# A change to a kernel

A Trainium2 kernel in raw Bass. Each change is traced through the code before it is run; then its result is given, and at the end why.

## The inputs

From the reference program:

~~~python
D_MODEL = 1024
BATCH = 1
SEQ = 512
DEPTH = 1
CHUNK = 64
Q_BLOCK = 128
ROPE_THETA = 500000.0
EPS = 1e-6
NEG = -1e30
MLA_HEADS = 8
MLA_Q_LORA = 384
MLA_KV_LORA = 256
MLA_NOPE = 64
MLA_ROPE = 32
MLA_V = 64
DSA_HEADS = 8
DSA_HEAD_DIM = 64
DSA_ROT = DSA_HEAD_DIM // 4
IDX_HEADS = 8
IDX_DIM = 64
IDX_ROT = IDX_DIM // 4
DSA_TOPK_MAX = 256
N_GROUPS = 8
EXPERTS_PER_GROUP = 4
N_EXPERTS = N_GROUPS * EXPERTS_PER_GROUP
EXPERT_FF = 256
TOPK_IN_GROUP = 2
IN_SIZES = (
    MLA_Q_LORA,
    MLA_KV_LORA,
    MLA_ROPE,
    DSA_HEADS * DSA_HEAD_DIM,
    DSA_HEADS * DSA_HEAD_DIM,
    DSA_HEADS * DSA_HEAD_DIM,
    IDX_HEADS * IDX_DIM,
    IDX_DIM,
    IDX_HEADS,
    D_MODEL,
    D_MODEL,
)
IN_WIDTH = sum(IN_SIZES)
N_META = 16
CONV_WIDTH = D_MODEL
CONV_KERNEL = 31
RWKV_HEAD = 64
RWKV_HEADS = D_MODEL // RWKV_HEAD
RWKV_WIDTH = RWKV_HEADS * RWKV_HEAD
DECAY_LORA = 64
ICLR_LORA = 64
GATE_LORA = 160
D_FF = 2816
FFN_KERNEL = 3
ALPHA = (2.0 * DEPTH) ** 0.25
def setup_inputs(seed=0):
    out = dict(first_inputs(seed))
    for name, value in second_inputs(seed + 1).items():
        if name != "x":
            out[name + "_2"] = value
    return out
def setup_inputs(seed=0):
    import zlib
    import numpy as np
    out = dict(_drawn_inputs(seed))
    spreads = {}
    factors = {'mla_q_norm_g': 2.944, 'b_router_group': 2.857, 'b_router_expert': 3.609}
    for name, (base, spread) in spreads.items():
        noise = np.random.default_rng([zlib.crc32(name.encode()), seed]).standard_normal(out[name].shape)
        drawn = base * np.exp(spread * noise) if base else spread * noise
        out[name] = __import__('jax').numpy.asarray(drawn.astype(out[name].dtype))
    for name, factor in factors.items():
        out[name] = (out[name] * factor).astype(out[name].dtype)
    return out
~~~

## The kernel

This version passes the check below. Parts that the changes do not touch are left out, as marked.

~~~python
import itertools
from contextlib import ExitStack
import numpy as np
import concourse.bass as bass
from concourse import mybir
F32 = mybir.dt.float32
F32R = mybir.dt.float32r
ALU = mybir.AluOpType
ACT = mybir.ActivationFunctionType
AX = mybir.AxisListType.X
P = 128
D = 1024
KD = D // P
T1 = 512
META = 16
T2 = T1 + META
T3 = T1 + 4
O3 = T2 - T3
# ... lines 19 to 23 left out
HEADS = 8
NOPE, ROPE_D = 64, 32
HD = 64
# ... lines 27 to 30 left out
D_FF = 2816
NF = D_FF // P
ALPHA = 2.0 ** 0.25
RH = 16
CH = 64
# ... lines 36 to 43 left out
SLAB0, _n = {}, 0
for _name, _c in SLAB_COUNTS:
    SLAB0[_name] = _n
# ... lines 47 to 78 left out
EPS_RMS, EPS_LN, EPS_GN = 0, 1, 2
# ... lines 80 to 129 left out
    kt, nt = -(-k // P), -(-n // width)
# ... lines 131 to 167 left out
    up = blocks(a["ffn_up_2"][0])
# ... lines 169 to 204 left out
def halves(t):
    return [(0, t)] if t <= 512 else [(0, t // 2), (t // 2, t)]
def fold(ap, t):
    return ap.rearrange("p (h w) -> p h w", h=len(halves(t)))
def program(nc, x_t, slabs, moe_slabs, params_d, router_bias, const0, const1, const2, meta_rows, final_row, out):
    top = ExitStack()
    with top:
        count = [0]
        first_sems = []
        def sem(name, first=None):
            count[0] += 1
            if first is None:
                return top.enter_context(nc.semaphore(name))
            first_sems.append(nc.alloc_semaphore(name=name))
            return first_sems[-1]
        def sbt(ctx, name, shape, dt=F32):
            return ctx.enter_context(nc.sbuf_tensor(name, shape, dt))
# ... lines 222 to 228 left out
        acc = [top.enter_context(nc.psum_tensor(f"acc{j}", [P, 2, 512], F32)) for j in range(4)]
# ... lines 230 to 235 left out
        def link(e, eng, ins):
            c = chains[e]
            c[1] += 1
            ins.then_inc(c[0], 1)
            eng.wait_ge(c[0], c[1])
        def k0(name, n=P, at=0):
            return c0[:, C0[name] + at:C0[name] + at + n]
        def pcol(name, k, rows=P):
            return par[0:rows, PCOL[name] + k:PCOL[name] + k + 1]
        def A(j, t, rows=P, r0=0):
            n = len(halves(t))
            return acc[j][r0:r0 + rows, 0:n, 0:t // n]
        issued, used = [0], [0]
        freed_by = {}
# ... lines 250 to 253 left out
        def load_slabs(sp, name=None):
# ... lines 255 to 259 left out
            for n in range(issued[0], stop):
                if n - RING in split_rank:
                    sp.wait_ge(lo_made, split_rank[n - RING] + 1)
                elif n >= RING:
                    sp.wait_ge(*freed_by[n - RING])
# ... lines 265 to 269 left out
        x_hi, x_lo, x_count = sem("x_hi_made"), sem("x_lo_made"), [0]
        x_scaled, x_full, fin_count = sem("x_scaled"), sem("x_full"), [0]
        split_rank = {}
        for name, cnt in SLAB_COUNTS:
            if name not in ("w_uq", "w_uk", "w_uv", "wa_up", "g_up"):
                for i in range(cnt):
                    split_rank[SLAB0[name] + i] = len(split_rank)
        in_split = list(split_rank)
        def slab_range(*names):
# ... lines 279 to 290 stand in the diff
            def act(self, act, n):
                if self.first is None:
                    self.first = self.next = n
                if n < self.next:
                    return
                self.next = n + 1
                slab_wait(act, n)
                before = split_rank[n] - self.depth
                if before >= split_rank[self.first]:
                    act.wait_ge(*freed_by[in_split[before]])
                nc.scalar.activation(self.hi[split_rank[n] % self.depth][:, :], ring[n % RING][:, :], ACT.Copy).then_inc(hi_made, 1)
            def pool(self, pool, n):
                if self.next_low is not None and n < self.next_low:
                    return
                self.next_low = n + 1
                pool.wait_ge(hi_made, split_rank[n] + 1)
                at = split_rank[n] % self.depth
                nc.gpsimd.tensor_tensor(self.lo[at][:, :], ring[n % RING][:, :], self.hi[at][:, :].bitcast(F32),
                                        ALU.subtract).then_inc(lo_made, 1)
            def begin(self, act, names, *operands):
                n = slab_range(*names)[0]
                self.act(act, n)
                x = operands[0]
                x.act(act, 0, x.kt // 2)
                self.act(act, n + 1)
                x.act(act, x.kt // 2, x.kt)
                for x in operands[1:]:
                    x.act(act)
# ... lines 319 to 325 left out
            def wait(self, pe, n):
                pe.wait_ge(lo_made, split_rank[n] + 1)
                return self.hi[split_rank[n] % self.depth], self.lo[split_rank[n] % self.depth]
        class Operand:
            def __init__(self, ctx, tag, kt, t, hi=None, lo=None):
                self.kt = kt
                self.hi, self.lo = (x if x is not None else sbt(ctx, f"{tag}_x{n}", [P, kt, t], F32R)
                                    for n, x in (("hi", hi), ("lo", lo)))
            def start(self, x, finish=None):
                self.x, self.base, self.finish = x, x_count[0], finish
                x_count[0] += self.kt
                if finish:
                    self.fin = fin_count[0]
                    fin_count[0] += self.kt
            def act(self, act, first=0, end=None):
                for k in range(first, end or self.kt):
                    if not self.finish:
                        nc.scalar.activation(self.hi[:, k, :], self.x(k), ACT.Copy).then_inc(x_hi, 1)
                        continue
                    scaling, func, gain, bias = self.finish
                    act.wait_ge(x_scaled, self.fin + k + 1)
                    if func is None:
                        nc.scalar.activation(self.hi[:, k, :], self.x(k), ACT.Copy).then_inc(x_hi, 1)
                        act.sem_inc(x_full, 1)
# ... lines 350 to 361 stand in the diff
                    if self.finish:
                        self.finish[0](k).then_inc(x_scaled, 1)
                        if k:
                            low(k - 1)
                    else:
                        low(k)
                if self.finish:
                    low(self.kt - 1)
            def wait(self, pe, k):
                pe.wait_ge(x_lo, self.base + k + 1)
        class Split:
            def __init__(self, hi, lo):
                self.hi, self.lo = hi, lo
            def wait(self, pe, k):
                pass
        class Tiles:
            def __init__(self, tiles):
                self.tiles = tiles
# ... lines 380 to 383 left out
        def tile_loop(act, w, stages, each, ahead=2, until=None):
            need = [t for name, kt, nt in stages for t in schedule(name, kt, nt)][:until]
            done = 0
            for i in range(len(need)):
                while done < min(i + ahead + 1, len(need)):
                    for n in need[done]:
                        w.act(act, n)
# ... lines 391 to 399 stand in the diff
                if isinstance(freed, list):
                    if first + i >= slots:
                        pe.wait_ge(freed[(first + i) % slots], (first + i) // slots)
                elif prior and i < slots:
                    pe.wait_ge(prior[0], prior[1] - slots + i + 1)
                elif first + i >= slots:
                    pe.wait_ge(freed, first + i - slots + 1)
                for k in range(kt):
# ... lines 408 to 410 left out
                    n, at = SLAB0[name] + b // 8, b % 8 * P
# ... lines 412 to 415 left out
                    else:
                        if b % 8 == 0:
                            hi, lo = w.wait(pe, n)
                        if i == 0:
                            x.wait(pe, k)
# ... lines 421 to 437 left out
        def normalize(tag, src, dst, kt, t, mean, gain, bias=None, eps=EPS_RMS, func=None, sent=None, left=None, enter=None, split=None):
            centre = bias is not None
            summed, centred, squared, sq_used, rooted, scaled = norm_sems
# ... lines 441 to 444 left out
            with ExitStack() as ctx:
# ... lines 446 to 448 left out
                with block() as b:
# ... lines 450 to 475 left out
                    def _(act):
# ... lines 477 to 491 left out
                        nc.scalar.activation(fold(std[:, :], t), A(1, t), ACT.Sqrt,
                                             bias=k0("eps", 1, eps)).then_inc(rooted, 1)
                        if split and enter:
                            split[0].act(act, split[0].ahead(split[1])[1])
                        if centre and not left:
                            for k in range(kt):
                                wait(act, scaled, k + 1)
                                ins = nc.scalar.activation(dst(k), dst(k), func or ACT.Identity, scale=gain(k),
                                                           bias=bias(k))
# ... lines 501 to 503 left out
                    def _(dve):
                        if centre:
                            wait(dve, summed, 1)
                            for k in range(kt):
                                nc.vector.tensor_tensor(fold(dst(k), t), fold(src(k), t), A(0, t),
                                                        ALU.subtract).then_inc(centred, 1)
                        wait(dve, rooted, 1)
# ... lines 511 to 513 left out
                        elif centre:
                            wait(dve, centred, kt)
                            wait(dve, squared, kt)
                            for k in range(kt):
                                nc.vector.tensor_tensor(dst(k), dst(k), rstd[:, :], ALU.mult).then_inc(scaled, 1)
                        else:
                            for k in range(kt):
                                nc.vector.scalar_tensor_tensor(out=dst(k), in0=src(k), scalar=gain(k),
                                                               in1=rstd[:, :], op0=ALU.mult, op1=ALU.mult)
                    if sent:
                        @b.sync
                        def _(sp):
                            done, stored, to = sent
                            for k in range(kt):
# ... lines 528 to 533 stand in the diff
        def first_block(first, xt):
            with ExitStack() as c1x:
                c1_at = -(-nc.sbuf_base // 32) * 32
                c1 = sbt(c1x, "c1", [P, N1])
                def k1(name, n=P, at=0):
                    return c1[:, C1[name] + at:C1[name] + at + n]
# ... lines 540 to 550 left out
                def arrived(eng, k):
                    if k == 0:
                        eng.wait_ge(c0_here, 16)
                    eng.wait_ge(x_here[k], 16)
                c1_here = sem("c1_here", True)
                with ExitStack() as mix:
# ... lines 557 to 559 left out
                    normalize("mix", lambda k: xt[:, k, :], lambda k: h[:, k, :], KD, T1, k0("mean1024"),
                              None, left=mix_rstd, enter=(load, arrived), split=(in_w, "c_q"))
# ... lines 562 to 571 left out
        def enter_second(x1, gain, xm, h, c2, turned, w, at):
# ... lines 573 to 575 left out
            added, gained, squared, centred, eased, rooted, normed = (sem("ent_" + n) for n in (
# ... lines 577 to 614 left out
                            mm = nc.tensor.transpose(bank(k)[:, t * P:(t + 1) * P], y[t][:, k * P:(k + 1) * P], k0("ident"))
# ... lines 616 to 677 left out
        def attention_part(att, mix, xt, h, k1, mix_rstd, c1_here, in_ctx, w, tables_at):
# ... lines 679 to 704 left out
            FIRST_ROPE, KR = 5, 10
# ... lines 706 to 885 left out
            up_ready, up_out, va_ready = sem("up_ready", True), sem("up_out", True), sem("va_ready", True)
# ... lines 887 to 949 left out
                        nc.tensor.matmul(acc[1][64:96, 1, :], k0("mean1024", 32), sq[k % 4][:, :], start=(k == 0),
                                         stop=(k == KD - 1)).then_inc(tallied, 1)
# ... lines 952 to 956 left out
                    pe_tiles(pe, w, "w_out", KD, KD, yx, T1, xo_ready, xo_out, then=behind, prior=(oy_out, 16))
# ... lines 958 to 979 left out
                    tile_loop(act, w, [("w_out", KD, 8)], take)
# ... lines 981 to 1076 left out
                    def low(p):
                        o = pairs[p][0][4]
                        dve.wait_ge(o_hi, p + 1)
                        nc.vector.tensor_tensor(to(p, o.lo), obank(p), to(p, o.hi).bitcast(F32), ALU.subtract).then_inc(o_lo, 1)
# ... lines 1081 to 1158 left out
                        mm = nc.tensor.transpose(by_token[:, tok, :], lgt[:, tok * P:(tok + 1) * P], k0("ident")[0:96, 0:96])
# ... lines 1160 to 1171 left out
                            nc.tensor.matmul(acc[3][:, 1, 8 * tok:8 * tok + 8], k1("before" if t == tok else "ones"),
                                             hot[:, t, :], start=(t == 0), stop=(t == tok))
# ... lines 1174 to 1271 left out
        def experts(mx, xt, x1, h, k1, for_seam):
# ... lines 1273 to 1277 left out
            AHEAD, RAW = MOE_AHEAD, MOE_RAW
# ... lines 1279 to 1343 left out
                            mm = nc.tensor.transpose(bank(5 + k // 4)[:, k % 4 * P:k % 4 * P + P], rows[:, k * P:(k + 1) * P], k0("ident"))
# ... lines 1345 to 1366 left out
                                mm = nc.tensor.transpose(bank(4)[:, f * P:(f + 1) * P], hid[e % 2][:, f * P:(f + 1) * P], k0("ident"))
# ... lines 1368 to 1542 left out
                    pool.sem_inc(y_free, 1)
                    fetch(0)
                    groups(pool, body)
        def second_block(pool_of_h, r_at, spare_at, h, c2, wa, enter):
# ... lines 1547 to 1554 stand in the diff
            here = lambda: -(-nc.sbuf_base // 32) * 32
            k_at = here()
            k = sbt(rx, "rw_k", [P, KD, T2])
            v_at = here()
            v = sbt(rx, "rw_v", [P, KD, T2])
            last_y = sem("last_y_stored")
            with ExitStack() as wx:
                with ExitStack() as cx:
                    cp = sbt(cx, "cp", [P, KD, TAPS - 1 + T2])
                    cv_at = here()
                    cv = sbt(cx, "cv", [P, KD, T2])
                    w = Weights(cx, "h", 3)
                    enter(w, k_at)
                    wc = wx.enter_context(nc.sbuf_tensor("rw_wc", [P, KD, 8], F32, side="right"))
                    a = wx.enter_context(nc.sbuf_tensor("rw_a", [P, KD, T2], F32, side="right"))
                    a_at = nc.sbuf_top
                    convolution_and_keys(cx, w, cp, cv, cv_at, v_at, a_at, wa, xg, h, r, k, v, a, wc, k2, last_y)
                recurrence(r, k, v, h, a, a, wc, k2, kk_r, last_y)
                with ExitStack() as mx:
# ... lines 1574 to 1580 stand in the diff
            count = dict(SLAB_COUNTS)
            at_tile = dict(zip(names, itertools.accumulate([0] + [count[n] for n in names])))
            MIX, KEY, VAL, GATE, OUT = (at_tile[n] for n in ("rw_r", "rw_k", "rw_v", "gate_a", "conv_out"))
            N_MIX = GATE - MIX
            mixed_in = ([r[:, i, :] for i in range(8)] + [k[:, i, :] for i in range(8)] + [v[:, i, :] for i in range(8)]
                        + [wa[:, :]] + [xg[:, i, :] for i in range(2)])
            ready, freed = sem("cv_ready"), [sem("cv_freed_even"), sem("cv_freed_odd")]
            slot = lambda i: A(i % 2, T2)
            free = lambda ins, i: ins.then_inc(freed[i % 2], 1)
            wait_free = lambda eng, i: eng.wait_ge(freed[i % 2], i // 2 + 1)
            wait_ready = lambda eng, i: eng.wait_ge(ready, i + 1)
# ... lines 1592 to 1594 left out
            s_made, summed, centred, squared, q_made, sq_summed, cv_rooted = (sem("cv_" + n) for n in (
# ... lines 1596 to 1598 left out
            tanhed, up_here, up_ready, up_read = sem("tanhed"), sem("wu_here"), sem("wu_ready"), sem("wu_read")
            ksq_made, ksq_used, rooted, bounded, inverted, owned = (sem("kk_" + n) for n in ("sq", "summed", "root", "bounded", "inverted", "owned"))
# ... lines 1601 to 1610 left out
            hi_at = -(-nc.sbuf_base // 32) * 32
            with ExitStack() as nx, block() as b:
                hx = Operand(nx, "h", KD, T2, lo=nc.alloc_sbuf_tensor_at("h_xlo", [P, KD, T2], F32R, offset=a_at))
                hx.start(lambda q: h[:, q, :])
                over = lambda n, i: nc.alloc_sbuf_tensor_at(n, [P, T2], F32, offset=hi_at + 4 * T2 * i)
# ... lines 1616 to 1619 left out
                late = sbt(nx, "late", [P, 3, T2])
# ... lines 1621 to 1921 left out
                    nc.gpsimd.tensor_copy(own[:, :, :], k0("ident")[0:16, 0:16].unsqueeze(2).to_broadcast([16, 16, 64])).then_inc(owned, 1)
# ... lines 1923 to 1960 left out
        def recurrence(r, k, v, kk, a, o, wc, k2, kk_r, last_y):
# ... lines 1962 to 1971 left out
            X_, M_, MT_, BACK = 0, 2, 4, 6
# ... lines 1973 to 2065 left out
            with ExitStack() as nx, block() as b:
# ... lines 2067 to 2090 left out
                JOINT = (X_, BACK)
                OUT = (BACK + 1, BACK)
                KEYED = (X_, M_)
# ... lines 2094 to 2101 left out
                    def items(ti):
                        for q in range(8):
                            for c, (c0_, cn) in enumerate(tiles[ti][2]):
                                yield q, c, c0_, cn
# ... lines 2106 to 2604 left out
        def group_norm_and_gate(xt, r, k, v, o, xg, k2, h, w):
# ... lines 2606 to 2609 left out
            with ExitStack() as nx, block() as b:
# ... lines 2611 to 2660 left out
                def _(act):
# ... lines 2662 to 2672 left out
                    for i in range(8):
                        act.wait_ge(scaled, i + 1)
                        nc.scalar.activation(o[:, i, O3:], o[:, i, O3:], ACT.Identity, scale=pcol("lnx_g", i),
                                             bias=pcol("lnx_b", i)).then_inc(shifted, 1)
                @b.vector
                def _(dve):
                    tt = nc.vector.tensor_tensor
# ... lines 2680 to 2687 left out
                    for i in range(8):
# ... lines 2689 to 2695 left out
                        tt(fold(v[:, i, O3:], T3), fold(v[:, i, O3:], T3), A(3, T3), ALU.mult).then_inc(bonus_read, 1)
                    dve.wait_ge(rooted, 1)
                    nc.vector.reciprocal(root[:, :], root[:, :]).then_inc(inverted, 1)
                    for i in range(8):
                        dve.wait_ge(spread, i + 1)
                        tt(fold(o[:, i, O3:], T3), fold(o[:, i, O3:], T3), A(i % 2, T3), ALU.mult).then_inc(scaled, 1)
# ... lines 2702 to 2706 left out
                def _(pool):
                    nc.gpsimd.tensor_copy(own[:, :, :], k0("ident")[0:16, 0:16].unsqueeze(2).to_broadcast([16, 16, 64])).then_inc(owned, 1)
                    w.pool(pool, w.ahead("gate_b")[0])
                    for i in range(8):
# ... lines 2711 to 2713 left out
                        nc.gpsimd.tensor_tensor(o[:, i, O3:], o[:, i, O3:], v[:, i, O3:], ALU.add).then_inc(added, 1)
                    pool.wait_ge(added, 8)
                @b.sync
                def _(sp):
                    h_back = sem("gn_h_back")
# ... lines 2719 to 2725 stand in the diff
            names = ["gate_b", "rw_out", "w_o2"]
            with ExitStack() as px, block() as b:
                hx, ox = Operand(px, "mg", KD, T3), Operand(px, "rwo", KD, T3)
                yx = Operand(px, "wo2", KD, T3, hi=hx.hi, lo=hx.lo)
                hx.start(lambda q: h[:, q, O3:])
# ... lines 2731 to 2736 stand in the diff
                    for name in names:
                        load_slabs(sp, name)
                    sp.wait_ge(back, 16)
                @b.tensor
# ... lines 2741 to 2747 stand in the diff
                    def take(i):
                        if i < 8:
                            act.wait_ge(g_ready, i + 1)
                            nc.scalar.activation(fold(gb[:, i, O3:], T3), A(i % 4, T3), ACT.Sigmoid,
                                                 bias=pcol("b_gate", 8 + i)).then_inc(g_out, 1)
                            ox.act(act, i, i + 1)
                        elif i < 16:
# ... lines 2755 to 2761 stand in the diff
                    ox.dve(dve)
                    for i in range(8):
                        dve.wait_ge(o_ready, i + 1)
                        dve.wait_ge(g_out, 8)
                        nc.vector.tensor_tensor(fold(gb[:, i, O3:], T3), fold(gb[:, i, O3:], T3), A(i % 4, T3),
                                                ALU.mult).then_inc(o_out, 1)
                        if i:
                            yx.low(dve, i - 1)
                    yx.low(dve, 7)
# ... lines 2771 to 2777 stand in the diff
                        w.pool(pool, n)
                    pool.wait_ge(back, 16)
                    for i in range(8):
                        pool.wait_ge(o_out, i + 1)
                        nc.gpsimd.tensor_tensor(y[:, i, O3:], y[:, i, O3:], gb[:, i, O3:], ALU.add).then_inc(y_done, 1)
# ... lines 2783 to 2826 stand in the diff
                            g = t[(2 * f + 1) % 4]
                            nc.scalar.activation(g[:, :], g[:, :], ACT.Silu).then_inc(silued, 1)
                        def round_hid(f):
                            act.wait_ge(hid_made, f + 1)
                            dx.act(act, f, f + 1)
                        def take(i):
                            act.wait_ge(up_ready, i + 1)
                            if i >= 4:
                                act.wait_ge(tapped, i - 3)
                            nc.scalar.activation(fold(up[i % 4][:, 2:2 + T3], T3), A(i % 4, T3), ACT.Copy).then_inc(up_read, 1)
# ... lines 2837 to 2842 left out
                        tile_loop(act, w, [("ffn_up", KD, 2 * NF)], take)
                        for f in range(EARLY, NF):
                            if f == NF - 4:
                                silu(NF - 1)
                                wd.act(act, down[2])
# ... lines 2848 to 2856 stand in the diff
                        for i in range(2 * NF):
                            f = i // 2 + NF * (i % 2)
                            tap = lambda j: par[:, o_w + 3 * f + j:o_w + 3 * f + j + 1]
                            d = t[i % 4][:, :]
                            dve.wait_ge(up_read, i + 1)
# ... lines 2862 to 2868 left out
                            if i % 2 and 0 <= i // 2 - 4 < EARLY:
                                dx.low(dve, i // 2 - 4)
                        for f in range(EARLY, NF):
                            dx.low(dve, f)
# ... lines 2873 to 2884 stand in the diff
                            if f >= NF - 2:
                                wd.pool(pool, down[f - NF + 2])
                            pool.wait_ge(silued, f + 1)
# ... lines 2888 to 2899 stand in the diff
                x1, gain, xm = first_block(first, xt)
                x2r_at = -(-nc.sbuf_base // 32) * 32
                x2r = sbt(second, "x2r", [P, 2, KD, T2])
                spare_at = [-(-nc.sbuf_base // 32) * 32]
# ... lines 2904 to 2906 left out
                wa = sbt(second, "wa", [P, T2])
                def enter(w, at):
# ... lines 2909 to 2924 left out
~~~

## The check

Each version is built for the chip and then run in the instruction-level simulator with its race detector on. The run must end, and the outputs must be finite and agree with the reference within bounds. A version can fail by a data race, a semaphore race, a deadlock, NaN or inf, wrong values, a read of memory that it has not written, or a refusal by the build. The simulator fills memory that was never written with NaN and refuses most reads of bytes that still belong to an earlier tile. The race detector takes semaphore waits and drains, with what follows from them, as order. Queue order serves between TensorE's matmuls and transposes, except in the row-tile case below; on another engine it does not order a compute instruction's write after an earlier compute instruction's read, whatever the distance. It also counts as data races, when nothing orders them, two engines on one PSUM bank and 32-partition quadrant, reads included; two matmuls from different row tiles of one tiling mode into one bank and quadrant; and two Pool instructions in which different Q7 cores both read or both write the same 16 partitions, the cores being counted from each operand's start partition. A wait on an engine's compute instruction covers its earlier compute instructions. Most reads of SBUF or PSUM bytes last written under another tensor's name are refused, padding included.

## Change 1, to the kernel above

~~~diff
--- before.py
+++ after.py
@@ -279,12 +279,13 @@
             table = dict(SLAB_COUNTS)
             return [SLAB0[m] + i for m in names for i in range(table[m])]
         class Weights:
-            def __init__(self, ctx, tag, depth=3, hi_at=None, side="left"):
+            def __init__(self, ctx, tag, depth=3, hi_at=None, side="left", lo_at=None):
                 self.depth = depth
                 own = lambda n: ctx.enter_context(nc.sbuf_tensor(f"{tag}_{n}", [P, 1024], F32R, side=side))
                 self.hi = [own(f"whi{i}") if hi_at is None else
                            nc.alloc_sbuf_tensor_at(f"{tag}_whi{i}", [P, 1024], F32R, offset=hi_at + 4096 * i) for i in range(depth)]
-                self.lo = [own(f"wlo{i}") for i in range(depth)]
+                self.lo = [own(f"wlo{i}") if lo_at is None else
+                           nc.alloc_sbuf_tensor_at(f"{tag}_wlo{i}", [P, 1024], F32R, offset=lo_at + 4096 * i) for i in range(depth)]
                 self.first = self.next_low = None
             def ahead(self, name):
                 return slab_range(name)[:2]
@@ -350,12 +351,12 @@
                     else:
                         nc.scalar.activation(self.hi[:, k, :], self.x(k), func, scale=gain(k), bias=bias(k)).then_inc(x_hi, 1)
                         nc.scalar.activation(self.x(k), self.x(k), func, scale=gain(k), bias=bias(k)).then_inc(x_full, 1)
-            def low(self, dve, k):
-                dve.wait_ge(x_hi, self.base + k + 1)
+            def low(self, eng, k, tensor_tensor=None):
+                eng.wait_ge(x_hi, self.base + k + 1)
                 if self.finish:
-                    dve.wait_ge(x_full, self.fin + k + 1)
-                nc.vector.tensor_tensor(self.lo[:, k, :], self.x(k), self.hi[:, k, :].bitcast(F32),
-                                        ALU.subtract).then_inc(x_lo, 1)
+                    eng.wait_ge(x_full, self.fin + k + 1)
+                (tensor_tensor or nc.vector.tensor_tensor)(self.lo[:, k, :], self.x(k), self.hi[:, k, :].bitcast(F32),
+                                                           ALU.subtract).then_inc(x_lo, 1)
             def dve(self, dve):
                 low = lambda k: self.low(dve, k)
                 for k in range(self.kt):
@@ -391,9 +392,22 @@
                     done += 1
                 if each:
                     each(i)
-        def pe_tiles(pe, w, name, kt, nt, x, t, ready, freed, rows=P, first=0, slots=4, then=None, ahead=None, mid=None, prior=None):
+        def pe_tiles(pe, w, name, kt, nt, x, t, ready, freed, rows=P, first=0, slots=4, then=None, ahead=None, mid=None, prior=None, lead=0):
             n_blocks = nt * kt
-            for i in range(nt):
+            if lead:
+                assert kt == 8 and lead <= w.depth and not first
+                sets = [w.wait(pe, SLAB0[name] + i) for i in range(lead)]
+                for k in range(kt):
+                    x.wait(pe, k)
+                    for i, (hi, lo) in enumerate(sets):
+                        for s, (t0, t1) in enumerate(halves(t)):
+                            for m, (wp, xp) in enumerate([(hi, x.hi), (hi, x.lo), (lo, x.hi)]):
+                                mm = nc.tensor.matmul(acc[i][0:rows, s, 0:t1 - t0], wp[:, k * P:k * P + rows], xp[:, k, t0:t1],
+                                                      start=(k == 0 and m == 0), stop=(k == kt - 1 and m == 2))
+                        if k == kt - 1:
+                            mm.then_inc(ready, 1)
+                            freed_by[SLAB0[name] + i] = (ready, i + 1)
+            for i in range(lead, nt):
                 j = (first + i) % slots
                 if ahead:
                     ahead(first + i)
@@ -528,6 +542,134 @@
                                 sp.wait_ge(done, k + 1)
                                 sp.dma_start(to[:, k, :], dst(k)).then_inc(stored, 16)
                             sp.wait_ge(stored, 16 * kt)
+        RUNNING = {"summed": 1, "guessed": 1, "centred": 8, "squared": 8, "s_done": 1, "q_used": 7, "totalled": 2, "noted": 1,
+                   "mean_diag": 1, "mean_out": 1, "var_made": 1, "rooted": 1, "rstd_diag": 1, "rstd_out": 1, "met": 8}
+        running = {}
+        rounds = [0]
+        class RunningNorm:
+            def __init__(self, tag, ctx, x, t, eps, tiles):
+                self.x, self.t, self.eps = x, t, eps
+                self.S, self.Q, self.sq, self.diag = tiles[0], tiles[1], tiles[2:6], tiles[6:8]
+                self.per = -(-(t // len(halves(t))) // P)
+                self.W = t // len(halves(t)) // self.per
+                self.n = self.per * len(halves(t))
+                self.small = [sbt(ctx, f"{tag}_small{i}", [P, self.n]) for i in range(6)]
+                if not running:
+                    running.update((name, sem("run_" + name)) for name in RUNNING)
+                self.base = {name: n * rounds[0] for name, n in RUNNING.items()}
+                rounds[0] += 1
+            def wait(self, eng, name, n):
+                eng.wait_ge(running[name], self.base[name] + n)
+            def off(self, c):
+                return c // self.per, c % self.per * self.W
+            def chunk(self, c):
+                return slice(c * self.W, (c + 1) * self.W)
+            def pe_guess(self, pe):
+                self.wait(pe, "summed", 1)
+                for s, (lo, hi) in enumerate(halves(self.t)):
+                    mm = nc.tensor.matmul(acc[3][:, s, 0:hi - lo], k0("mean1024"), self.S[:, lo:hi], start=True, stop=True)
+                mm.then_inc(running["guessed"], 1)
+            def pe_total(self, bank, left, first):
+                for c in range(self.n):
+                    mm = nc.tensor.matmul(acc[0][0:self.W, bank, c:c + 1], left[:, self.chunk(c)], k0("mean1024", 1),
+                                          start=first and c == 0, stop=not first and c == self.n - 1)
+                return mm
+            def pe_spread(self, j, diag):
+                for c in range(self.n):
+                    s, at = self.off(c)
+                    mm = nc.tensor.matmul(acc[j][:, s, at:at + self.W], k0("mean1024")[0:self.W, :],
+                                          diag[0:self.W, self.chunk(c)], start=True, stop=True)
+                return mm
+            def pe_end(self, pe):
+                self.wait(pe, "s_done", 1)
+                self.pe_total(0, self.S, True)
+                self.wait(pe, "q_used", 7)
+                self.pe_total(1, self.Q, True)
+                self.wait(pe, "centred", 8)
+                self.pe_total(0, self.x(7), False).then_inc(running["totalled"], 1)
+                self.wait(pe, "squared", 8)
+                self.pe_total(1, self.sq[3], False).then_inc(running["totalled"], 1)
+                self.wait(pe, "mean_diag", 1)
+                self.pe_spread(3, self.diag[0]).then_inc(running["mean_out"], 1)
+                self.wait(pe, "rstd_diag", 1)
+                self.pe_spread(2, self.diag[1]).then_inc(running["rstd_out"], 1)
+            def dve_tile(self, dve, i, evicted):
+                tt, stt = nc.vector.tensor_tensor, nc.vector.scalar_tensor_tensor
+                x, t, S, Q, sq = self.x, self.t, self.S, self.Q, self.sq
+                def centre(k):
+                    stt(out=fold(x(k), t), in0=A(3, t), scalar=-4.0, in1=fold(x(k), t), op0=ALU.mult,
+                        op1=ALU.add).then_inc(running["centred"], 1)
+                def add(k):
+                    self.wait(dve, "centred", k + 1)
+                    link("dve", dve, tt(S, S, x(k), ALU.add))
+                if i == 1:
+                    dve.wait_ge(evicted, 2)
+                    tt(S, x(0), x(1), ALU.add).then_inc(running["summed"], 1)
+                if i == 3:
+                    dve.wait_ge(evicted, 4)
+                    self.wait(dve, "summed", 1)
+                    self.wait(dve, "guessed", 1)
+                    for k in range(4):
+                        centre(k)
+                    link("dve", dve, stt(out=fold(S, t), in0=A(3, t), scalar=-8.0, in1=fold(S, t), op0=ALU.mult, op1=ALU.add))
+                    add(2)
+                    add(3)
+                if i >= 4:
+                    dve.wait_ge(evicted, i + 1)
+                    centre(i)
+                if i == 4:
+                    add(4)
+                    self.wait(dve, "squared", 2)
+                    tt(Q, sq[0], sq[1], ALU.add).then_inc(running["q_used"], 2)
+                for k in {4: (2, 3), 5: (4,), 6: (5, 6)}.get(i, ()):
+                    if k == 4:
+                        add(5)
+                    if k == 5:
+                        self.wait(dve, "centred", 7)
+                        tt(S, S, x(6), ALU.add).then_inc(running["s_done"], 1)
+                    self.wait(dve, "squared", k + 1)
+                    self.wait(dve, "q_used", k)
+                    tt(Q, Q, sq[k % 4], ALU.add).then_inc(running["q_used"], 1)
+            def dve_end(self, dve):
+                tt, ts, W, n = nc.vector.tensor_tensor, nc.vector.tensor_scalar, self.W, self.n
+                mean, mm, var, std, rstd = (x[0:W, 0:n] for x in self.small[0:5])
+                def diagonal(to, col):
+                    for c in range(n):
+                        ins = ts(to[0:W, self.chunk(c)], k0("ident")[0:W, 0:W], col[:, c:c + 1], float(D), ALU.mult, ALU.mult)
+                    return ins
+                self.wait(dve, "totalled", 1)
+                nc.vector.tensor_copy(mean, acc[0][0:W, 0, 0:n]).then_inc(running["noted"], 1)
+                self.wait(dve, "noted", 1)
+                link("dve", dve, tt(mm, mean, mean, ALU.mult))
+                diagonal(self.diag[0], mean).then_inc(running["mean_diag"], 1)
+                self.wait(dve, "totalled", 2)
+                tt(var, acc[0][0:W, 1, 0:n], mm, ALU.subtract).then_inc(running["var_made"], 1)
+                self.wait(dve, "rooted", 1)
+                link("dve", dve, nc.vector.reciprocal(rstd, std))
+                diagonal(self.diag[1], rstd).then_inc(running["rstd_diag"], 1)
+                for k in range(2):
+                    self.dve_mean(dve, k)
+            def dve_mean(self, dve, k):
+                self.wait(dve, "mean_out", 1)
+                nc.vector.tensor_tensor(fold(self.x(k), self.t), fold(self.x(k), self.t), A(3, self.t),
+                                        ALU.subtract).then_inc(running["met"], 1)
+            def dve_scale(self, dve, k):
+                self.wait(dve, "rstd_out", 1)
+                self.wait(dve, "met", k + 1)
+                return nc.vector.tensor_tensor(fold(self.x(k), self.t), fold(self.x(k), self.t), A(2, self.t), ALU.mult)
+            def act_table(self, act):
+                nc.scalar.activation(self.small[5][:, 0:1], k0("eps", 1, self.eps), ACT.Sqrt)
+            def act_tile(self, act, i):
+                for k in range(4) if i == 3 else range(i, i + 1) if i > 3 else ():
+                    self.wait(act, "centred", k + 1)
+                    if k >= 4:
+                        self.wait(act, "q_used", k - 3)
+                    nc.scalar.activation(self.sq[k % 4], self.x(k), ACT.Square).then_inc(running["squared"], 1)
+            def act_end(self, act):
+                W, n = self.W, self.n
+                self.wait(act, "var_made", 1)
+                nc.scalar.activation(self.small[3][0:W, 0:n], self.small[2][0:W, 0:n], ACT.Sqrt,
+                                     bias=k0("eps", 1, self.eps)[0:W, :]).then_inc(running["rooted"], 1)
         loaded, h_turned = sem("inputs_loaded"), sem("h_turned")
         gain_in, meta_in = sem("ent_gain_in"), sem("ent_meta_in")
         v_back = [sem("v_back_first"), sem("v_back_rest")]
@@ -1547,8 +1689,8 @@
             def k2(name, n=CH, at=0):
                 return c2[:, C2[name] + at:C2[name] + at + n]
             with ExitStack() as rx:
-                mixers(rx, pool_of_h, h, k2, wa, enter)
-            ffn(h, r_at, spare_at)
+                ln1, fw, fw_at = mixers(rx, pool_of_h, h, k2, wa, enter)
+            ffn(h, r_at, spare_at, ln1, fw, fw_at)
         def mixers(rx, pool_of_h, h, k2, wa, enter):
             xg = sbt(rx, "xg", [P, 2, T2])
             kk_r, r = pool_of_h[:, :, :, :].rearrange("p s k t -> p s (k t)"), pool_of_h[:, 1, :, :]
@@ -1574,7 +1716,11 @@
                     w = Weights(mx, "mg")
                     with ExitStack() as gx:
                         group_norm_and_gate(sbt(gx, "gn_scratch", [P, KD, T1]), r, k, v, a, xg, k2, h, w)
-                    merge(h, r, k, a, w)
+                    assert v_at % 32 == 0 and v_at - k_at == 4 * KD * T2
+                    fw_at = v_at - 8192
+                    fw = Weights(None, "ff", 3, fw_at, lo_at=fw_at + 12288)
+                    ln1 = merge(h, r, k, a, w, fw)
+            return ln1, fw, fw_at
         def convolution_and_keys(cx, w, cp, cv, cv_at, v_at, a_at, wa, xg, h, r, k, v, a, wc, k2, last_y):
             kk = h
             names = ["conv_in", "rw_r", "rw_k", "rw_v", "rw_wa", "rw_g", "gate_a", "conv_out"]
@@ -2719,7 +2865,7 @@
                     sp.dma_start(h[:, :, :], h_d).then_inc(h_back, 16)
                     load_slabs(sp, "g_up")
                     sp.wait_ge(h_back, 16)
-        def merge(h, y, gb, o, w):
+        def merge(h, y, gb, o, w, fw):
             back = sem("unspilled")
             g_ready, g_out, o_ready, o_out, y_done = (sem("mg_" + n) for n in ("g_ready", "g_out", "o_ready", "o_out", "y_done"))
             w_ready, w_out = sem("mg_w_ready"), sem("mg_w_out")
@@ -2731,6 +2877,8 @@
                 ox.start(lambda q: o[:, q, O3:])
                 yx.start(lambda q: y[:, q, O3:])
                 parts = slab_range(*names)
+                ln = RunningNorm("ln1", px, lambda q: h[:, q, O3:], T3, EPS_LN, [o[:, q, O3:] for q in range(8)])
+                to_ffn = slab_range("ffn_up")[:3]
                 @b.sync
                 def _(sp):
                     sp.dma_start(y[:, :, :], y_d).then_inc(back, 16)
@@ -2741,7 +2889,9 @@
                 def _(pe):
                     pe_tiles(pe, w, "gate_b", KD, 8, hx, T3, g_ready, g_out)
                     pe_tiles(pe, w, "rw_out", KD, 8, ox, T3, o_ready, o_out, prior=(g_out, 8))
-                    pe_tiles(pe, w, "w_o2", KD, 8, yx, T3, w_ready, w_out, prior=(o_out, 8))
+                    pe_tiles(pe, w, "w_o2", KD, 8, yx, T3, w_ready, w_out, slots=3, prior=(o_out, 8),
+                             then=lambda i: ln.pe_guess(pe) if i == 2 else None)
+                    ln.pe_end(pe)
                 @b.scalar
                 def _(act):
                     w.begin(act, ["gate_b"], hx)
@@ -2755,7 +2905,14 @@
                             act.wait_ge(y_done, i - 7)
                             act.wait_ge(g_ready, 8)
                             yx.act(act, i - 8, i - 7)
+                        else:
+                            if i == 16:
+                                ln.act_table(act)
+                            for n in {22: to_ffn[:1], 23: to_ffn[1:]}.get(i, ()):
+                                fw.act(act, n)
+                            ln.act_tile(act, i - 16)
                     tile_loop(act, w, [(name, KD, 8) for name in names], take)
+                    ln.act_end(act)
                 @b.vector
                 def _(dve):
                     hx.dve(dve)
@@ -2771,7 +2928,9 @@
                     for i in range(8):
                         dve.wait_ge(w_ready, i + 1)
                         nc.vector.scalar_tensor_tensor(out=fold(h[:, i, O3:], T3), in0=fold(h[:, i, O3:], T3), scalar=ALPHA,
-                                                       in1=A(i % 4, T3), op0=ALU.mult, op1=ALU.add).then_inc(w_out, 1)
+                                                       in1=A(i % 3, T3), op0=ALU.mult, op1=ALU.add).then_inc(w_out, 1)
+                        ln.dve_tile(dve, i, w_out)
+                    ln.dve_end(dve)
                 @b.gpsimd
                 def _(pool):
                     for n in parts[:11]:
@@ -2783,44 +2942,54 @@
                         w.pool(pool, parts[11 + i])
                     for n in parts[19:]:
                         w.pool(pool, n)
-        def ffn(h, free_at, spare_at):
+                    for n in to_ffn:
+                        fw.pool(pool, n)
+            return ln
+        def ffn(h, free_at, spare_at, ln1, w, w_at):
             up_ready, up_read, tapped, silued, hid_made = (sem("ff_" + n) for n in ("up_ready", "up_read", "tapped", "silued", "hid"))
             dn_ready, dn_out, stored = sem("ff_dn_ready"), sem("ff_dn_out"), sem("out_stored")
             with ExitStack() as fx:
+                low_at = -(-nc.sbuf_base // 32) * 32
+                low = sbt(fx, "ff_low", [P, (w_at + 24576 - low_at) // 4])
+                assert low_at < w_at and nc.sbuf_base >= w_at + 24576
                 hid = sbt(fx, "ff_hid", [P, NF, T3])
                 ht = lambda q: h[:, q, O3:]
-                ln1_rstd = sbt(fx, "ln1_rstd", [P, T3])
                 wd = Weights(fx, "fd", 2, free_at)
                 EARLY = 8
-                spare = [free_at + 2 * 4096 + 4 * T1 * i for i in range(4)] + spare_at
+                spare = [free_at + 2 * 4096 + 4 * T1 * i for i in range(4)] + spare_at + [
+                    low_at + 4 * T1 * i for i in range((w_at - low_at) // (4 * T1))]
                 early = [(f"fd_x{n}{f}", f + (n == "lo") * EARLY) for n in ("hi", "lo") for f in range(EARLY)]
                 early = [nc.alloc_sbuf_tensor_at(name, [P, T1], F32R, offset=spare[i]) if i < len(spare) else sbt(fx, name, [P, T1], F32R)
                          for name, i in early]
                 fd_hi, fd_lo = early[:EARLY], early[EARLY:]
                 up_at = -(-nc.sbuf_base // 32) * 32
-                w = Weights(fx, "ff")
-                normalize("ln1", ht, ht, KD, T3, k0("mean1024"), None, True, EPS_LN, left=ln1_rstd, split=(w, "ffn_up"))
                 with ExitStack() as ux, block() as b:
                     hx = Operand(ux, "ff", KD, T3)
-                    assert nc.sbuf_base >= up_at + 4 * T1 * 2 * (NF - EARLY)
+                    late = [w_at + 4 * T1 * i for i in range(12)] + [up_at + 4 * T1 * i for i in range(16)]
+                    assert len(late) == 2 * (NF - EARLY) and nc.sbuf_base >= late[-1] + 4 * T1
                     up = [sbt(ux, f"ff_up{i}", [P, 2 + T3]) for i in range(4)]
                     t = [sbt(ux, f"ff_t{i}", [P, T3]) for i in range(4)]
-                    over = lambda name, i: nc.alloc_sbuf_tensor_at(name, [P, T1], F32R, offset=up_at + 4 * T1 * i)
+                    over = lambda name, i: nc.alloc_sbuf_tensor_at(name, [P, T1], F32R, offset=late[i])
                     fd_hi += [over(f"fd_xhi{f}", f - EARLY) for f in range(EARLY, NF)]
                     fd_lo += [over(f"fd_xlo{f}", f + NF - 2 * EARLY) for f in range(EARLY, NF)]
                     padded = sem("ff_padded")
-                    hx.start(ht, (lambda q: nc.vector.tensor_tensor(ht(q), ht(q), ln1_rstd[:, :], ALU.mult),
-                                  ACT.Identity, lambda q: pcol("ln1_g", q), lambda q: pcol("ln1_b", q)))
+                    hx.start(ht, (None, ACT.Identity, lambda q: pcol("ln1_g", q), lambda q: pcol("ln1_b", q)))
+                    on = lambda q: h[:, q, META:]
+                    ln2 = RunningNorm("ln2", ux, on, T1, EPS_LN, [x[:, 0:T1] for x in up + t])
+                    mean2, mean2_here, out_made = sbt(ux, "ln2_mean", [P, T1]), sem("ff_mean_here"), sem("out_made")
+                    scaled2, off2 = sem("ff_scaled"), sem("ff_mean_off")
                     dx = Operand(ux, "fd", NF, T1, hi=Tiles(fd_hi), lo=Tiles(fd_lo))
                     dx.start(lambda f: hid[:, f, T3 - T1:])
                     down = slab_range("ffn_down")
                     @b.tensor
                     def _(pe):
-                        pe_tiles(pe, w, "ffn_up", KD, 2 * NF, hx, T3, up_ready, up_read)
-                        pe_tiles(pe, wd, "ffn_down", NF, 8, dx, T1, dn_ready, dn_out, prior=(up_read, 2 * NF))
+                        pe_tiles(pe, w, "ffn_up", KD, 2 * NF, hx, T3, up_ready, up_read, lead=2)
+                        pe_tiles(pe, wd, "ffn_down", NF, 8, dx, T1, dn_ready, dn_out, slots=3, prior=(up_read, 2 * NF),
+                                 then=lambda i: ln2.pe_guess(pe) if i == 2 else None)
+                        ln2.pe_end(pe)
                     @b.scalar
                     def _(act):
-                        w.begin(act, ["ffn_up"], hx)
+                        hx.act(act)
                         act.wait_ge(padded, 4)
                         def silu(f):
                             act.wait_ge(tapped, 2 * f + 2)
@@ -2848,9 +3017,22 @@
                             round_hid(f)
                         for n in down[3:]:
                             wd.act(act, n)
+                        ln2.act_table(act)
+                        for i in range(8):
+                            ln2.act_tile(act, i)
+                        ln2.act_end(act)
+                        ln2.wait(act, "mean_out", 1)
+                        nc.scalar.activation(mean2[:, :], acc[3][:, 0, :], ACT.Copy).then_inc(mean2_here, 1)
+                        for k in range(8):
+                            act.wait_ge(scaled2, k + 1)
+                            nc.scalar.activation(on(k), on(k), ACT.Identity, scale=pcol("ln2_g", k),
+                                                 bias=pcol("ln2_b", k)).then_inc(out_made, 1)
                     @b.vector
                     def _(dve):
-                        hx.dve(dve)
+                        for k in range(8):
+                            ln1.dve_scale(dve, k).then_inc(x_scaled, 1)
+                            if k + 2 < 8:
+                                ln1.dve_mean(dve, k + 2)
                         o_w = PCOL["ffn_dw"]
                         for i in range(4):
                             nc.vector.memset(up[i][:, 0:2], 0.0).then_inc(padded, 1)
@@ -2873,12 +3055,23 @@
                         for i in range(8):
                             dve.wait_ge(dn_ready, i + 1)
                             nc.vector.scalar_tensor_tensor(out=h[:, i, META:], in0=h[:, i, META:], scalar=ALPHA,
-                                                           in1=acc[i % 4][:, 0, :], op0=ALU.mult, op1=ALU.add).then_inc(dn_out, 1)
+                                                           in1=acc[i % 3][:, 0, :], op0=ALU.mult, op1=ALU.add).then_inc(dn_out, 1)
+                            ln2.dve_tile(dve, i, dn_out)
+                        ln2.dve_end(dve)
+                        for k in range(8):
+                            if k >= 5:
+                                dve.wait_ge(off2, k - 4)
+                                nc.vector.tensor_tensor(on(k), on(k), acc[2][:, 0, :], ALU.mult).then_inc(scaled2, 1)
+                                continue
+                            ln2.dve_scale(dve, k).then_inc(scaled2, 1)
+                            if 2 <= k + 2 < 5:
+                                ln2.dve_mean(dve, k + 2)
                     @b.gpsimd
                     def _(pool):
                         parts = slab_range("ffn_up")
-                        for n in parts[:4]:
-                            w.pool(pool, n)
+                        for k in range(KD):
+                            hx.low(pool, k, nc.gpsimd.tensor_tensor)
+                        w.pool(pool, parts[3])
                         for f in range(NF):
                             for n in parts[2 * f + 4:2 * f + 6]:
                                 w.pool(pool, n)
@@ -2888,12 +3081,16 @@
                             nc.gpsimd.tensor_tensor(hid[:, f, :], t[2 * f % 4][:, :], t[(2 * f + 1) % 4][:, :],
                                                     ALU.mult).then_inc(hid_made, 1)
                         wd.all_pool(pool, ["ffn_down"])
+                        pool.wait_ge(mean2_here, 1)
+                        for k in range(5, 8):
+                            nc.gpsimd.tensor_tensor(on(k), on(k), mean2[:, :], ALU.subtract).then_inc(off2, 1)
                     @b.sync
                     def _(sp):
                         load_slabs(sp, "ffn_down")
-            ht = lambda q: h[:, q, META:]
-            normalize("ln2", ht, ht, KD, T1, k0("mean1024"), lambda q: pcol("ln2_g", q), lambda q: pcol("ln2_b", q), EPS_LN,
-                      sent=(sem("out_made"), stored, out))
+                        for k in range(8):
+                            sp.wait_ge(out_made, k + 1)
+                            sp.dma_start(out[:, k, :], on(k)).then_inc(stored, 16)
+                        sp.wait_ge(stored, 16 * 8)
         with ExitStack() as second:
             with ExitStack() as first:
                 xt = first.enter_context(nc.sbuf_tensor("xt", [P, KD, T1], F32, side="right"))
~~~

### Trace

1. Hunks in order.
- `Weights`: optional `lo_at`, `lo` slabs at fixed offsets.
- `Operand.low`: engine and function become parameters; `x_hi`, `x_full`, `x_lo`.
- `pe_tiles`: `lead` runs the first tiles k-outer into `acc[0..lead-1]`; `ready`, `freed_by`.
- `RunningNorm`: semaphores `run_*`, tiles S, Q, `sq`, `diag`, `small`; banks `acc[0]`, `acc[2]`, `acc[3]`.
- `second_block`, `mixers`: `fw` at `v_at - 8192`, 24576 bytes.
- `merge`: `ln` over `o[:, q, O3:]`; `w_o2` on 3 slots; `fw.act`, `fw.pool` for three `ffn_up` slabs.
- `ffn`: `ff_low`, new `spare` and `late` offsets, `ln2` over `up + t`, `hx.low` on Pool, output DMA in the block; both `normalize` calls removed.

2. Shapes. T3 = 516: halves of 258, per = 3, W = 86, n = 6. T1 = 512: per = 4, W = 128, n = 4. `rwo` lies in SBUF tensor `rw_a`, written under that name. `stt` and `tt` each take one PSUM input, and Pool operands `on(k)`, `mean2`, `hx.lo` are SBUF. `fw.hi[0..1]` cover `v_at - 8192` to `v_at`; slab q of `k` is 2112 bytes, so these 8192 bytes are `gb` slabs 4 (in part) to 7. `fw.hi[2]` and the three `lo` end at `v_at + 16384`, inside `v` (16896 bytes).

3. Semaphore totals per round. `centred`: 4 at i = 3, one each for i = 4..7, 8. `q_used`: 2 + (k = 2, 3) + (k = 4) + (k = 5, 6) = 7. `totalled` 2. `met` for ln1: 2 in `dve_end` plus k + 2 = 2..7 in `ffn`, 8. For ln2: 2 plus tiles 2, 3, 4, 5 in all; the largest wait is `met` 8 + 5 at k = 4, which is reached. `q_used` jumps 0 to 2 in one increment, while ScalarE at k = 4 waits for `k - 3` = 1: a value inside one jump by one instruction, so a single increment meets it.

4. Deadlock in `merge`? `pe_guess` follows tile 2 and waits `summed`, which VectorE raises at i = 1 after `w_out` 2; no PE work beyond tile 1 is needed. ScalarE `take(19)` waits `centred` 1, which needs tile 19 on TensorE. `tile_loop` with `ahead=2` has converted slabs through i + 2 before `each(i)`, so slab 19 exists. Slab 22 is converted before `take(20)`; tile 20's `centre(4)` needs only slab 20. VectorE at i = 4 waits `squared` 2, from `take(19)`, which needs only `centre(0..3)`. Pool's `fw.pool` calls come after all `parts`. No cycle appears.

5. `acc[3]` and `pe_guess`. The last reader is VectorE's `o_out` 8 (tile 7, `A(3)`). `prior=(o_out, 8)` with `slots=3` waits 6, 7, 8 at i = 0, 1, 2, so tile 2 carries `o_out` 8 ahead of the guess. Tile 0 writes `acc[0]`, last read at `o_out` 5, and waits 6; covered. In `ffn`, `prior=(up_read, 44)` waits 42, 43, 44; `acc[3]` was read at `up_read` 44.

6. `pe_total` into `acc[0]`, both banks. Tile 6 uses slot 0 and VectorE reads it at `w_out` 7. `s_done` is raised later in `dve_tile(6)` on the same engine, and a wait covers earlier instructions. Accumulation: `start` only at c = 0 clears the bank's bits on the quadrants written; the Trainium skill's "PSUM — Partial Sum Buffer" says later matmuls without the flag overwrite where the bit is clear and add where it is set. Columns 1..5 overwrite, and the second pass adds. Bank 1's start clears only bank 1. `tensor_copy` of bank 0 after `totalled` 1 overlaps only TensorE writes to bank 1.

7. S overwrites `o[:, 0]`. ScalarE's and VectorE's `ox` reads of `o` precede `x_lo`, which TensorE waited on before `o_ready`; VectorE waited on `w_ready`, later still. `sq` writes on ScalarE follow `centred`, which inherits that chain. The S update at i = 3 follows `guessed`, so the PE read of S is over.

8. Values. The guess g is `mean1024 · (x0 + x1)`; `centre` subtracts 4g; S minus 8g equals x0' + x1'. Adding x2'..x6' and PE's x7' gives the mean of x'. `diagonal` multiplies by D = 1024 and `pe_spread` by 1/1024, so each token's value is broadcast. Var = E[x'²] − mean². Consistent.

9. `fw.hi[0]` over `gb` slabs. `fw.act` at `take(22)` comes after `take(21)` waited `centred` 6, which follows `w_ready` 6, thus `yx.wait` on `x_lo` for k = 7, thus `y_done` 8. Pool's reads of `gb` are therefore ordered first. `fw.first` is set at slab 0, so `before` is below `split_rank[first]` for all three. Names: TensorE reads these bytes as `ff_whi*`, the same objects; `ff_low` is never read.

10. New neighbours on ScalarE in `ffn`: `ln2.act_tile` writes `sq = tiles[2:6]` = `up[2], up[3], t[0], t[1]`; earlier readers are VectorE taps, ScalarE's own `silu` and Pool's `hid_made` products. `centred` follows `dn_ready`, which follows `dx.wait` for f = 21 and so `hid_made` 22. Covered. `diag` = `t[2], t[3]` likewise.

11. The `mean_out` readers for ln2. TensorE: `pe_spread(3, ...)` raises `mean_out` after writing `acc[3][:, 0, :]`. ScalarE: `ln2.wait(act, "mean_out", 1)`, then `activation(mean2[:, :], acc[3][:, 0, :], ACT.Copy)`. VectorE: `dve_end` calls `dve_mean(0)`, `dve_mean(1)`, each waiting only `mean_out` and reading `A(3, 512)` = `acc[3][:, 0:1, 0:512]`, then tiles 2, 3, 4 in the last loop. Both read bank 0 of `acc[3]`, all 128 partitions. Does any wait separate them? VectorE's `dve_mean(0)` comes after `rooted`, raised by `act_end`, which precedes the copy on ScalarE; that orders nothing about the copy itself. ScalarE's copy waits on `var_made` and `mean_out`; both come before any `dve_mean`. `mean2_here` is awaited only by Pool; VectorE reaches it through `off2` at k = 5, after all five `dve_mean` reads. `scaled2` is awaited by ScalarE after the copy. So the copy and the five VectorE reads are unordered in both directions. The Trainium skill's "PSUM — Partial Sum Buffer" states that a ScalarE read with a VectorE read on one bank and quadrant collides, and the check counts reads as such a race.

12. Remaining places. `lead=2` writes `acc[0]`, `acc[1]` while VectorE reads `acc[2]`, `acc[3]` for ln1; tile 2 into `acc[2]` follows `x_lo` for k = 7, hence `dve_scale(7)`, and `dve_mean(7)` precedes that. Pool's `hx.low` waits `x_hi` and `x_full`. The `late` tiles over `w_at` depend on lines 2848 onward, partly left out. The space total cannot be formed: allocations below `ff_low` are left out, `w` no longer allocates 24 KiB, and a `spare_at` line is left out.

13. Weighing. No printed line makes the build refuse, though the asserts on `low_at` and `late` are not evaluated here. The counts, waits and arithmetic through `merge` and most of `ffn` close. The one fault that holds on every schedule is step 11: ScalarE's copy into `mean2` and VectorE's `dve_mean` reads share bank 0 of `acc[3]` with no semaphore between them. The forecast is a data race reported as a PSUM bank conflict near the end of `ffn`.

Verdict before the run: it fails with a data race (chance of passing: 10 in 100).

### Result

The version failed with a data race.

~~~text
PsumBankConflict: PSUM bank conflict (core 0): Activation READ(acc3) and the earlier DVE READ(acc3) both use PSUM bank 6, partitions 0-31, and nothing orders them: the earlier instruction is DVE instruction #1976 and engine Activation is only synchronized with DVE instructions through #1969.
Prior Instruction I-20471 : DVE TensorTensor wait:S[run_mean_out]>=2 out=[dt.float32@x2r_set+544:[[8448, 128], [1, 512]]] in=[dt.float32@x2r_set+544:[[8448, 128], [1, 512]], dt.float32@acc3_set:[[1024, 128], [1, 512]]] op=AluOpType.subtract  update:S[run_met]++1
Current Instruction I-19977 : ACT Activation wait:S[run_mean_out]>=2 out=[dt.float32@ln2_mean_set:[[512, 128], [1, 512]]] in=[dt.float32@acc3_set:[[1024, 128], [1, 512]], 0, 1, 0] func=ActivationFunctionType.Copy  update:S[ff_mean_here]++1
~~~

## Trying a fix

Step 11 found this fault. The earlier `DVE` read, #1976, writes `x2r_set+544`, slab 1, so it is `dve_mean(1)`. `Activation`, the copy into `ln2_mean_set`, is ordered only through #1969. Both wait `run_mean_out` 2 and read `acc3`, bank 6. VectorE must await `mean2_here` before its first mean read.

~~~diff
--- before.py
+++ after.py
@@ -631,5 +631,5 @@
                     self.wait(dve, "q_used", k)
                     tt(Q, Q, sq[k % 4], ALU.add).then_inc(running["q_used"], 1)
-            def dve_end(self, dve):
+            def dve_end(self, dve, copied=None):
                 tt, ts, W, n = nc.vector.tensor_tensor, nc.vector.tensor_scalar, self.W, self.n
                 mean, mm, var, std, rstd = (x[0:W, 0:n] for x in self.small[0:5])
@@ -648,4 +648,6 @@
                 link("dve", dve, nc.vector.reciprocal(rstd, std))
                 diagonal(self.diag[1], rstd).then_inc(running["rstd_diag"], 1)
+                if copied is not None:
+                    dve.wait_ge(copied, 1)
                 for k in range(2):
                     self.dve_mean(dve, k)
@@ -3058,5 +3060,5 @@
                                                            in1=acc[i % 3][:, 0, :], op0=ALU.mult, op1=ALU.add).then_inc(dn_out, 1)
                             ln2.dve_tile(dve, i, dn_out)
-                        ln2.dve_end(dve)
+                        ln2.dve_end(dve, mean2_here)
                         for k in range(8):
                             if k >= 5:
~~~

All five `dve_mean` reads now follow ScalarE's copy, so bank 0 of `acc[3]` has one reader at a time. The copy needs `mean_out` and `rooted`; VectorE raises `mean_diag` and `var_made` before the new wait, so no cycle forms. `mean2_here` keeps its single increment, and no space is added. What remains is a fault hidden in the last scaling, the Pool subtractions, the output DMAs or the final values; their printed waits close, so passing is likely. Chance of passing: 88 in 100.

The patched version passed the check.

The run confirms that the wait on `mean2_here` cures the fault, adding only this order. The result covers the simulator; the patched version was not run on a chip. It gives up the overlap of ScalarE's copy with VectorE's mean subtractions.

"VectorE must await `mean2_here`" is too strong: the opposite order would serve. In "The copy needs `mean_out` and `rooted`", the second is not a wait: the copy waits for `mean_out` and, through `act_end`, for `var_made`, and ScalarE itself raises `rooted` just ahead of it.

## Why change 1 failed

The deciding rule is that two engines may not use one PSUM bank and quadrant unordered, reads included. The check states it, and the Trainium skill's "PSUM — Partial Sum Buffer" reports the error and wrong data. A chip would be harmed whenever the two reads overlap (not run). Before the change, `normalize` kept them apart: VectorE took the mean from `A(0, t)` and ScalarE the variance from `A(1, t)`, in different banks.

The trace in hindsight. Step 11 decided it, and its finding holds. Step 2 says "`rwo` lies in SBUF tensor `rw_a`"; it is `o` that is `rw_a`, while `rwo` tags operand `ox`, with its own hi and lo tensors. Step 2's "each take one PSUM input" should read at most one, since `tt(S, S, x(k), ALU.add)` has none. Step 10 leaned on a branch of `pe_tiles` whose condition is left out, though `x.wait(pe, k)` itself is printed; steps 12 and 13 named what they did not evaluate: the `late` tiles, the space total and the asserts. Of these, the first half of the assert on `late` can be evaluated: 12 + 16 = 28 = 2 * (22 - 8). The run reached the race, so the build and asserts held; the patched version keeps those lines, and its pass clears them in the simulator.

To carry over. When a change makes two engines use one PSUM bank and 32-partition quadrant, reads included, check that semaphore waits, directly or through other engines, order one access after the other, in either direction. A shared wait on the producing matmul orders neither reader against the other.
